# A change to a kernel

A Trainium2 kernel in Tile. Each change is traced through the code before it is run; then its result is given, and at the end why.

## The inputs

From the reference program:

~~~python
D_MODEL = 1024
BATCH = 1
SEQ = 256
DEPTH = 1
HEAD_DIM = 64
ROPE_DIM = HEAD_DIM // 4
ROPE_THETA = 500000.0
DIFF_HEADS = 4
DIFF_V_DIM = 2 * HEAD_DIM
NSA_HEADS = 8
NSA_KV_HEADS = 2
NSA_GROUP = NSA_HEADS // NSA_KV_HEADS
N_BRANCH = 3
CMP_BLOCK = 32
CMP_STRIDE = 16
CMP_HIDDEN = 4 * HEAD_DIM
SEL_BLOCK = 64
SEL_TOP_N = 16
WINDOW = 512
D_FF = 2816
Q_BLOCK = 128
SEL_Q_CHUNK = 64
MIX_WIDTH = DIFF_HEADS * DIFF_V_DIM + NSA_HEADS * HEAD_DIM
IN_SIZES = (DIFF_HEADS * 2 * HEAD_DIM, DIFF_HEADS * 2 * HEAD_DIM, DIFF_HEADS * DIFF_V_DIM,
            NSA_HEADS * HEAD_DIM) + (NSA_KV_HEADS * HEAD_DIM,) * 6 + (NSA_HEADS * N_BRANCH,)
IN_WIDTH = sum(IN_SIZES)
EPS = 1e-6
NEG_INF = -1e30
FORCE_SCORE = 1e9
DEPTH_2 = 2
ATTN_HEADS = 16
ATTN_KV_HEADS = 4
ATTN_GROUP = ATTN_HEADS // ATTN_KV_HEADS
ATTN_HEAD_DIM = 64
ATTN_Q_DIM = ATTN_HEADS * ATTN_HEAD_DIM
ATTN_KV_DIM = ATTN_KV_HEADS * ATTN_HEAD_DIM
ATTN_IN_DIM = ATTN_Q_DIM + 2 * ATTN_KV_DIM
WINDOW_2 = 128
def setup_inputs(seed=0):
    out = dict(first_inputs(seed))
    for name, value in second_inputs(seed + 1).items():
        if name != "x":
            out[name + "_2"] = value
    return out
def setup_inputs(seed=0):
    import zlib
    import numpy as np
    out = dict(_drawn_inputs(seed))
    spreads = {}
    factors = {'lambda_k1': 8.0,
     'lambda_q2': 8.0,
     'cmp_pe_k': 8.0,
     'attn_q_gain_2': 7.648,
     'attn_k_gain_2': 8.0,
     'gdn_norm_2': 3.486,
     'ffn_conv_b_2': 5.572,
     'attn_sinks_2': 8.0}
    for name, (base, spread) in spreads.items():
        noise = np.random.default_rng([zlib.crc32(name.encode()), seed]).standard_normal(out[name].shape)
        drawn = base * np.exp(spread * noise) if base else spread * noise
        out[name] = jnp.asarray(drawn.astype(out[name].dtype))
    for name, factor in factors.items():
        out[name] = (out[name] * factor).astype(out[name].dtype)
    return out
~~~

## The kernel

This version passes the check below. Parts that the changes do not touch are left out, as marked.

~~~python
import numpy as np
from contextlib import ExitStack
import concourse.bass as bass
import concourse.tile as tile
from concourse import mybir
from concourse._compat import with_exitstack
F32 = mybir.dt.float32
BF16 = mybir.dt.bfloat16
F32R = mybir.dt.float32r
I32 = mybir.dt.int32
AF = mybir.ActivationFunctionType
OP = mybir.AluOpType
AX = mybir.AxisListType
PSUM = bass.MemoryType.PSUM
DRAM = bass.MemoryType.DRAM
LAG = 4
NRAW = 3
NBIG = 14
U = 1.3
LEAD = 8
NORM = 8.0
EPS = 1e-6
MAGIC = 1597463007.0
BIG = 1e30
INV_FREQ = [1.0, 0.1939227432012558, 0.03760603070259094, 0.007292664609849453,
            0.0014142135623842478, 0.00027424818836152554, 5.3182957344688475e-05,
            1.0313385246263351e-05]
def split_bits(v, bits):
    m, e = np.frexp(v)
    hi = np.ldexp(np.round(m * 2.0 ** bits), int(e) - bits)
    return float(hi), v - hi
def host_consts():
    p = np.arange(128)
    cols, at = [], {}
    def put(name, a):
        a = np.asarray(a, np.float32).reshape(128, -1)
        at[name] = (sum(c.shape[1] for c in cols), a.shape[1])
        cols.append(a)
    put("idn", np.eye(128))
    causal = np.where(p[None, :] <= p[:, None], 0.0, -BIG)
    put("cm", np.concatenate([np.zeros((128, 128)), causal], 1))
    put("wm", np.concatenate([np.where(p[None, :] > p[:, None], 0.0, -BIG), causal], 1))
    t = np.arange(2)[None, :, None] * 128 + p[:, None, None]
    c = np.arange(16)[None, None, :]
    ok = (c * 16 + 31 <= t) & (c < 15)
    put("cv", ok)
    put("cn", np.where(ok, 0.0, -BIG))
    pos = np.arange(256, dtype=np.float32)
    ang = pos[:, None] * np.asarray(INV_FREQ, np.float32)[None, :]
    for name, f in (("cos", np.cos), ("sin", np.sin)):
        a = f(ang).astype(np.float32)
        a = np.concatenate([a, a], 1).reshape(2, 128, 16).transpose(1, 0, 2)
        put(name, a)
    put("inv", np.broadcast_to(np.asarray(INV_FREQ, np.float32), (128, 8)))
    put("pos_e", np.where(p[None, :] < p[:, None], 0.0, BIG))
    put("neg_et", np.where(p[None, :] >= p[:, None], 0.0, -BIG))
    for b in (16, 32, 64):
        s, d = p[:, None], p[None, :]
        m = (s // (2 * b) == d // (2 * b)) & (s // b % 2 == 0) & (d // b % 2 == 1)
        put(f"lv{b}", np.where(m, -1.0, 0.0) + np.eye(128))
    put("tri", (p[:, None] <= p[None, :]))
    y = np.arange(2)[None, :, None]
    s = np.arange(16)[None, None, :]
    put("bm", np.where((p[:, None, None] // 16 % 2 == y) & (s < p[:, None, None] % 16), -1.0, 0.0))
    put("ym", p[:, None] % 2 == np.arange(2)[None, :])
    put("mb", np.where(p[:, None] // 16 == np.arange(8)[None, :], 0.5, 0.0))
    return np.ascontiguousarray(np.concatenate(cols, 1)), at
class Kern:
    def __init__(self, ctx, tc, ins, at, out):
        self.tc, self.nc, self.i, self.out = tc, tc.nc, ins, out
        nc = self.nc
        def pool(n, b, **k):
            return ctx.enter_context(tc.tile_pool(name=n, bufs=b, **k))
        self.per = pool("per", 1)
        self.raw = pool("raw", NRAW)
        self.wk = pool("wk", 2)
        self.w2k = dict(ws=4, wp=2, wt=2, wa=2)
        self.sm = pool("sm", 2)
        self.big = pool("big", NBIG)
        self.ps = pool("ps", 2, space=PSUM)
        self.dr = pool("dr", 1, space=DRAM)
        self.units, self.gains, self.pend = {}, {}, set()
        self.ahead = LAG
        self.x = [self.per.tile([128, 1024], F32, name=f"x{t}") for t in range(2)]
        for t in range(2):
            nc.sync.dma_start(self.x[t], ins["x"][0, t * 128:t * 128 + 128, :])
        cst = self.per.tile([128, ins["consts"].shape[1]], F32, name="cst")
        nc.sync.dma_start(cst, ins["consts"])
        self.c = {n: cst[:, o:o + w] for n, (o, w) in at.items()}
        self.idn = self.c["idn"]
        self.xTh = self.per.tile([128, 8, 256], F32R, name="xTh")
        self.xTl = self.per.tile([128, 8, 256], F32R, name="xTl")
    def slot(self, name, dt=F32):
        return self.big.tile([128, 2048], dt, name=name, tag="big")
    def work(self, tag, *sh):
        t = self.wk.tile([128, 512], F32, name=tag, bufs=self.w2k[tag])
        if not sh:
            return t
        pat = " ".join("abcd"[:len(sh)])
        n = int(np.prod(sh))
        return t[:, :n].rearrange(f"p ({pat}) -> p {pat}", **dict(zip("abcd", sh))) if len(sh) > 1 else t[:, :n]
    def bank(self, tag, k=None):
        q = self.ps.tile([128, 512], F32, name=tag, bufs=4)
        return q if k is None else q.rearrange("p (k n) -> p k n", k=k)
    def unit(self, W, k0, nk, c0, ncol, rows=None, shared=False):
        key = (W.tensor.name, W.offset, k0, c0)
        if shared:
            self.pend ^= {key}
        if key in self.units:
            return self.units[key]
        nc = self.nc
        n = nk * ncol
        raw = self.raw.tile([128, 1024], F32, name="raw")
        def v(t):
            return t[:, :n].rearrange("p (k c) -> p k c", c=ncol)
        if rows is None:
            nc.sync.dma_start(v(raw), W[k0 * 128:(k0 + nk) * 128, c0:c0 + ncol]
                              .rearrange("(k p) c -> p k c", p=128))
        else:
            for j, r in enumerate(rows):
                nc.sync.dma_start(raw[j * 64:j * 64 + 64, :ncol], W[r:r + 64, c0:c0 + ncol])
        u = self.slot("u", F32R)
        hi, lo = u[:, :1024], u[:, 1024:]
        nc.scalar.copy(hi[:, :n], raw[:, :n])
        nc.vector.tensor_tensor(lo[:, :n], raw[:, :n], hi[:, :n], op=OP.subtract)
        self.units[key] = (v(hi), v(lo))
        return self.units[key]
    def gain(self, g):
        key = (g.tensor.name, g.offset)
        if key not in self.gains:
            t = self.wk.tile([128, 1024], F32, name="gb")
            self.nc.sync.dma_start(t, g[None, :].to_broadcast([128, 1024]))
            self.gains[key] = t
        return self.gains[key]
    def bcast_load(self, pool, name, src, n):
        t = pool.tile([128, n], F32, name=name)
        self.nc.sync.dma_start(t, src[None, :].to_broadcast([128, n]))
        return t
    def split(self, hi, lo, src):
        self.nc.scalar.copy(hi, src)
        self.nc.vector.tensor_tensor(lo, src, hi, op=OP.subtract)
    def mm3(self, out, xh, xl, wh, wl, first, last):
        mm = self.nc.tensor.matmul
        mm(out, xh, wh, start=first, stop=False)
        mm(out, xh, wl, start=False, stop=False)
        mm(out, xl, wh, start=False, stop=last)
    def rsqrt1(self, s, inv, post=1.0):
        g = self.nc.gpsimd
        c = post / inv ** 0.5
        y = self.sm.tile([128, 1], F32, name="ry")
        h = self.sm.tile([128, 1], F32, name="rh")
        p = self.sm.tile([128, 1], F32, name="rp")
        g.tensor_scalar(y.bitcast(I32), s.bitcast(I32), -0.5, MAGIC + np.log2(c) * 2.0 ** 23,
                        op0=OP.mult, op1=OP.add)
        g.tensor_scalar(h, s, -0.5 / c ** 2, None, op0=OP.mult)
        for _ in range(3):
            g.tensor_scalar(p, y, y[:, 0:1], h[:, 0:1], op0=OP.mult, op1=OP.mult)
            g.tensor_scalar(y, p, 1.5, y[:, 0:1], op0=OP.add, op1=OP.mult)
        return y
    def rsqrtn(self, ss, inv, eps):
        g = self.nc.gpsimd
        n = ss.shape[1]
        a, y, p = (self.sm.tile([128, n], F32, name=f"r{k}{n}") for k in "ayp")
        g.tensor_scalar(a, ss, inv, eps, op0=OP.mult, op1=OP.add)
        g.tensor_scalar(y.bitcast(I32), a.bitcast(I32), -0.5, MAGIC, op0=OP.mult, op1=OP.add)
        g.tensor_scalar(a, a, -0.5, None, op0=OP.mult)
        for _ in range(3):
            g.tensor_tensor(p, y, y, op=OP.mult)
            g.tensor_tensor(p, p, a, op=OP.mult)
            g.tensor_scalar(p, p, 1.5, None, op0=OP.add)
            g.tensor_tensor(y, p, y, op=OP.mult)
        return y
    def row_rsqrt(self, src, post=1.0):
        nc = self.nc
        ss = [self.sm.tile([128, 1], F32, name=f"ss{h}") for h in range(2)]
        junk = self.wk.tile([128, 512], BF16, name="junk", bufs=1)
        for h in range(2):
            nc.scalar.activation(junk, src[h], AF.Square, accum_out=ss[h])
        s = self.sm.tile([128, 1], F32, name="ss")
        nc.gpsimd.tensor_scalar(s, ss[0], ss[1][:, 0:1], EPS * 1024.0, op0=OP.add, op1=OP.add)
        return self.rsqrt1(s, 1.0 / 1024.0, post)
    def prenorm(self, t, g):
        nc = self.nc
        x, gb = self.x[t], self.gain(g)
        xn = self.wk.tile([128, 1024], F32, name="xn")
        sl = [slice(0, 512), slice(512, 1024)]
        r = self.row_rsqrt([x[:, s] for s in sl])
        for s in sl:
            nc.vector.tensor_tensor(xn[:, s], x[:, s], gb[:, s], op=OP.mult)
        for h in range(2):
            nc.vector.tensor_scalar(xn[:, sl[h]], xn[:, sl[h]], r[:, 0:1], None, op0=OP.mult)
            q = self.transposes([xn[:, (h * 4 + j) * 128:(h * 4 + j + 1) * 128] for j in range(4)])
            self.split(self.xTh[:, h * 4:h * 4 + 4, t * 128:t * 128 + 128],
                       self.xTl[:, h * 4:h * 4 + 4, t * 128:t * 128 + 128], q)
    def transposes(self, srcs):
        p, n = srcs[0].shape
        q = self.bank("tr")
        v = q[:n, :len(srcs) * p].rearrange("n (k p) -> n k p", p=p)
        for j, s in enumerate(srcs):
            self.nc.tensor.transpose(v[:, j, :], s, self.idn[:p, :p])
        return v
    def post_norm(self, t, q, g, scale):
        nc = self.nc
        gb = self.gain(g)
        y = self.wk.tile([128, 1024], F32, name="xn")
        r = self.row_rsqrt(q, scale)
        sl = [slice(0, 512), slice(512, 1024)]
        for h in range(2):
            nc.vector.tensor_tensor(y[:, sl[h]], q[h], gb[:, sl[h]], op=OP.mult)
        for h in range(2):
            nc.vector.scalar_tensor_tensor(self.x[t][:, sl[h]], y[:, sl[h]], r[:, 0:1],
                                           self.x[t][:, sl[h]], op0=OP.mult, op1=OP.add)
    def residual(self, t, q):
        for h in range(2):
            xs = self.x[t][:, h * 512:h * 512 + 512]
            self.nc.vector.tensor_tensor(xs, q[h], xs, op=OP.add)
    def linA(self, t, W, c0, ncol, evac):
        q = self.bank("lin")
        nk = 2 if ncol > 128 else 8
        for k0 in range(0, 8, nk):
            wh, wl = self.unit(W, k0, nk, c0, ncol, shared=True)
            for k in range(nk):
                kk = k0 + k
                self.mm3(q[:, :ncol], self.xTh[:, kk, t * 128:t * 128 + 128],
                         self.xTl[:, kk, t * 128:t * 128 + 128], wh[:, k, :], wl[:, k, :],
                         kk == 0, kk == 7)
            if k0 + nk == 8:
                evac(q)
            yield U if nk == 2 else 2 * U
    def linK(self, t, W, kts, hh, hl, fin, rows=None, k_off=0):
        q = [self.bank("lin") for _ in range(2)]
        for n, k in enumerate(kts):
            wh, wl = self.unit(W, k + k_off, 1, 0, 1024, rows(k) if rows else None, shared=True)
            xh, xl = (z[k // 8][:, k % 8, t * 128:t * 128 + 128] for z in (hh, hl))
            for h in range(2):
                s = slice(h * 512, h * 512 + 512)
                self.mm3(q[h], xh, xl, wh[:, 0, s], wl[:, 0, s], n == 0, n == len(kts) - 1)
            if n == len(kts) - 1:
                fin(t, q)
            yield U
    def linB(self, W, ct):
        v = self.bank("lin", 2)
        mm = self.nc.tensor.matmul
        for k0 in (0, 4):
            wh, wl = self.unit(W, k0, 4, ct * 128, 256)
            for j in range(2):
                for k in range(4):
                    kk = k0 + k
                    a, b = wh[:, k, j * 128:j * 128 + 128], wl[:, k, j * 128:j * 128 + 128]
                    xh, xl = self.xTh[:, kk, :], self.xTl[:, kk, :]
                    kw = dict(skip_group_check=True)
                    mm(v[:, j, :], a, xh, start=(kk == 0 and j == 0), stop=False, **kw)
                    mm(v[:, j, :], a, xl, start=False, stop=False, **kw)
                    mm(v[:, j, :], b, xh, start=False, stop=(kk == 7), **kw)
        return v
    def conv(self, acc, g, taps, bias):
        nc, n = self.nc, len(taps)
        if bias is None:
            nc.scalar.activation(acc, g, AF.Copy, scale=taps[-1])
        else:
            nc.scalar.activation(acc, g, AF.Identity, bias=bias, scale=taps[-1])
        for d in range(1, n):
            nc.vector.scalar_tensor_tensor(acc[:, d:], g[:, :256 - d], taps[n - 1 - d], acc[:, d:],
                                           op0=OP.mult, op1=OP.add)
    def columns(self, name, rows):
        n = sum(r.shape[0] for r in rows)
        a = self.work("wa", 128)
        o = 0
        for r in rows:
            self.nc.sync.dma_start(a[o:o + r.shape[0], :], r)
            o += r.shape[0]
        q = self.transposes([a[:n, :]])
        c = self.per.tile([128, n], F32, name=name)
        self.nc.scalar.copy(c, q[:, 0, :])
        return c
    def ffn_setup(self):
        i = self.i
        self.fcv = [self.columns(f"cv{l}", [i["ffn_conv_2"][l].rearrange("k (c p) -> (k c) p", p=128),
                                            i["ffn_conv_b_2"][l].rearrange("(c p) -> c p", p=128)])
                    for l in range(2)]
    def glu_lead(self, t, st):
        if "uT" not in st:
            st["uT"] = self.slot("uT").rearrange("p (k n) -> p k n", k=8)
        for c0 in range(0, LEAD * 128, 512):
            def evac(q, c0=c0):
                tmp = self.work("wa")
                self.nc.scalar.copy(tmp, q)
                p = self.transposes([tmp[:, j * 128:j * 128 + 128] for j in range(4)])
                self.nc.scalar.copy(st["uT"][:, c0 // 128:c0 // 128 + 4, t * 128:t * 128 + 128], p)
            yield from self.linA(t, st["Wu"], c0, 512, evac)
    def glu_both(self, st):
        nc = self.nc
        hh, hl = st["hh"], st["hl"] = [], []
        setups = st.get("setups", [])
# ... lines 295 to 315 left out
    def glu(self, t, st):
        yield from self.glu_lead(t, st)
        yield lambda: self.glu_both(st)
        yield from self.linK(t, st["Wd"], range(st["FF"] // 128), st["hh"], st["hl"], st["fin"])
    def rope(self, q, d, cos, sin):
# ... lines 321 to 323 left out
        a = self.wk.tile([128, 128], F32, name="ra")[:, :n]
        b = self.wk.tile([128, 128], F32, name="rb")[:, :n]
# ... lines 326 to 336 left out
    def scores(self, lhs, rhs, nk):
        v = self.bank("tr")[:, :len(lhs) * nk].rearrange("p (h k) -> p h k", k=nk)
        for j, (a, b) in enumerate(zip(lhs, rhs)):
            self.nc.tensor.matmul(v[:, j, :], a, b, start=True, stop=True)
        return v
    def softmax(self, q, mask, sink=None):
# ... lines 343 to 345 left out
        mx, nm, rs, r = (self.sm.tile([128, 4], F32, name=n, bufs=4) for n in ("mx", "nm", "rs", "rr"))
# ... lines 347 to 357 left out
        if sink is not None:
            es = self.sm.tile([128, 4], F32, name="es")
# ... lines 360 to 364 left out
    def probsT(self, s):
        H, nk = s.shape[1:]
        nb = nk // 128
        p = self.transposes([s[:, h, b * 128:b * 128 + 128] for b in range(nb) for h in range(H)])
        o = self.work("wp", nb * H, 128)
        self.nc.any.tensor_copy(o, p)
        return o.rearrange("p (b h) n -> p b h n", b=nb)
    def pipelined(self, items, depth=2):
        q = []
        for start, finish in items:
            q.append((finish, start()))
            yield 1.5
            if len(q) >= depth:
                f, a = q.pop(0)
                f(a)
                yield 1.2
        for f, a in q:
            f(a)
            yield 1.2
    def kv_bank(self, t, qT, kT, v, on, nk, mask, first, last, sink=None, gate=None):
        nc = self.nc
        def start():
            s, r = self.softmax(self.scores(qT, [kT] * len(qT), nk), mask, sink)
            if gate is not None:
                nc.vector.tensor_tensor(r[:, :len(qT)], r[:, :len(qT)], gate, op=OP.mult)
            return s, r
        def finish(a):
            s, r = a
            for j in range(len(qT)):
                nc.vector.tensor_scalar(s[:, j, :], s[:, j, :], r[:, j:j + 1], None, op0=OP.mult)
            pT = self.probsT(s)
            for kb in range(nk // 128):
                nc.tensor.matmul(on(), v[kb], pT[:, kb], start=(first and kb == 0),
                                 stop=(last and kb == nk // 128 - 1), skip_group_check=True)
        return start, finish
    def mix_setup(self):
# ... lines 401 to 406 left out
        sm = self.sm.tile([128, 2], F32, name="lsum")
        nc.vector.tensor_reduce(sm, pr, axis=AX.X, op=OP.add)
        nc.scalar.activation(sm, sm, AF.Exp)
        self.lam = self.per.tile([128, 1], F32, name="lam")
# ... lines 411 to 413 left out
        self.w2 = self.per.tile([128, 2, 2, 64], F32, name="w2")
# ... lines 415 to 418 left out
    def split_slots(self, st):
        for n in ("mh", "ml"):
            st[n] = [self.slot(n, F32R).rearrange("p (k n) -> p k n", k=8)]
# ... lines 422 to 425 left out
        def take(*sh):
            nonlocal o, cur
            n = int(np.prod(sh))
            if o + n > 2048:
                cur, o = tiles.pop(0), 0
            v = cur[:, o:o + n]
            o += n
            return v.rearrange("p (a b) -> p a b", a=sh[0]) if len(sh) == 2 else v
        return take
    def mix_alloc(self, st):
        take = self.carve([self.slot(f"mx{k}") for k in range(3)])
        st["qdT"] = [take(4, 128) for _ in range(2)]
        st["kdT"] = take(4, 256)
        st["dv"] = [take(512) for _ in range(2)]
        st["nqT"] = [take(4, 128) for _ in range(2)]
        st["kT"] = [take(256) for _ in range(2)]
        st["v"] = [[take(128) for _ in range(2)] for _ in range(2)]
        st["gate"] = [take(8, 3) for _ in range(2)]
        st["vcB"] = take(8, 64)
        self.split_slots(st)
        st["kcvc"] = self.dr.tile([256, 256], F32, name="kcvc")
    def mixer(self, t, st):
# ... lines 448 to 450 left out
        W = i["w_in"][0]
# ... lines 452 to 455 left out
        def heads(dst_of):
            def evac(q):
                d = self.work("wa")
                nc.scalar.copy(d, q)
                self.rope(q.rearrange("p (h d) -> p h d", d=64), d.rearrange("p (h d) -> p h d", d=64), cos, sin)
                p = self.transposes([d[:, j * 128:j * 128 + 128] for j in range(4)])
                nc.any.tensor_copy(dst_of, p)
            return evac
        def ev_dv(q):
            nc.scalar.copy(st["dv"][t], q)
        def ev_nq(q):
            d = self.work("wa")
            dv = d.rearrange("p (i g d) -> p g i d", i=4, g=2)
            qv = q.rearrange("p (g i d) -> p g i d", g=2, i=4)
            nc.scalar.copy(dv, qv)
            self.rope(qv, dv, cos, sin)
            p = self.transposes([d[:, j * 128:j * 128 + 128] for j in range(4)])
            nc.any.tensor_copy(st["nqT"][t], p)
        def kv_branch(q, b):
            d = self.wk.tile([128, 128], F32, name="kr")
            nc.scalar.copy(d, q[:, 0:128])
            self.rope(q[:, 0:128].rearrange("p (h d) -> p h d", d=64), d.rearrange("p (h d) -> p h d", d=64), cos, sin)
            p = self.transposes([d])
            nc.any.tensor_copy(st["kT"][b][:, ts], p[:, 0, :])
            nc.scalar.copy(st["v"][b][t], q[:, 128:256])
        def ev_4(q):
            d = self.work("wa", 256)
            nc.scalar.copy(d, q[:, 0:256])
            nc.sync.dma_start(st["kcvc"][ts, :], d)
            kv_branch(q[:, 256:512], 0)
        def ev_5(q):
            kv_branch(q[:, 0:256], 1)
            g = st["gate"][t]
            nc.scalar.activation(g, q[:, 256:280].rearrange("p (h b) -> p h b", b=3), AF.Tanh, scale=0.5)
            nc.vector.tensor_scalar(g, g, 0.5, 0.5, op0=OP.mult, op1=OP.add)
        def rows(k):
            return None if k < 4 else (512 + (k - 4) * 64, 768 + (k - 4) * 64)
        def proj(*chunks):
            for c0, ev in chunks:
                yield from self.linA(t, W, c0, min(512, 2840 - c0), ev)
        def spare():
            if t == 1:
                yield 6.0
                yield from self.compress(st)
        yield from proj((2048, ev_4))
        yield from merge(spare(), self.mix_rest(t, st, proj, heads, ev_dv, ev_nq, ev_5, nk, mask, rows))
    def mix_rest(self, t, st, proj, heads, ev_dv, ev_nq, ev_5, nk, mask, rows):
        ts = slice(t * 128, t * 128 + 128)
        yield from proj((0, heads(st["qdT"][t])), (512, heads(st["kdT"][:, :, ts])), (1024, ev_dv))
        yield from merge(self.diff(t, st, nk, mask), proj((1536, ev_nq), (2560, ev_5)))
        out = self.linK(t, self.i["w_out"][0], range(8), st["mh"], st["ml"], st["fin"], rows)
        yield from self.nsa(t, st, nk, mask)
        yield from out
    def diff(self, t, st, nk, mask):
# ... lines 510 to 513 left out
            def start():
                pr = []
                for m in range(2):
                    rw = slice(m * 64, m * 64 + 64)
                    q = self.scores([st["qdT"][t][rw, h0 + j, :] for j in range(hg)],
                                    [st["kdT"][rw, h0 + j, :nk] for j in range(hg)], nk)
                    pr.append(self.softmax(q, mask))
                return pr
# ... lines 522 to 541 left out
        ss = self.sm.tile([128, 4], F32, name="mx", bufs=4)
# ... lines 543 to 557 left out
        def on(g, h0):
            def get():
                if not box:
                    box.append(self.bank("lin"))
                return box[0][g * 64:g * 64 + 64, h0 * 128:(h0 + hg) * 128]
            return get
# ... lines 564 to 580 left out
    def compress(self, st):
        nc, i = self.nc, self.i
        blk = self.slot("blk")
        nc.gpsimd.memset(blk[:64], 0.0)
        kc = st["kcvc"]
        for a in range(2):
# ... lines 587 to 591 left out
        bT = self.wk.tile([128, 16, 64], F32, name="xn")
# ... lines 593 to 599 left out
        for a, n in enumerate(("cmp_k_w1", "cmp_v_w1")):
            for k0 in range(0, 16, 4):
                raw = self.raw.tile([128, 1024], F32, name="raw")
# ... lines 603 to 626 left out
        kb = self.sm.tile([128, 32], F32, name="kcB", bufs=1)
# ... lines 628 to 639 left out
    def cmp(self, t, st, on):
# ... lines 641 to 645 left out
        s = self.wk.tile([128, 8, 16], F32, name="kr")
        cn, cv = (self.c[n][:, None, t * 16:t * 16 + 16].to_broadcast([128, 8, 16]) for n in ("cn", "cv"))
        m, r = (self.sm.tile([128, 8], F32, name=n) for n in ("cmx", "cmr"))
# ... lines 649 to 660 left out
        pT = self.wk.tile([128, 128], F32, name="kr")
# ... lines 662 to 665 left out
    def swa_setup(self):
# ... lines 667 to 670 left out
        pi = self.sm.tile([128, 2], I32, name="pos_i")
        nc.sync.dma_start(pi, i["positions_2"][0].rearrange("(t p) -> p t", p=128))
        pf = self.sm.tile([128, 2], F32, name="pos_f")
        nc.vector.tensor_copy(pf, pi)
        sh = [128, 2, 8]
        a, k = (self.sm.tile(sh, F32, name=n) for n in ("ang", "angk"))
# ... lines 677 to 686 left out
        hp = self.sm.tile([128, 1], F32, name="halfpi")
        nc.vector.memset(hp, float(np.pi / 2))
        ab = self.sm.tile(sh, F32, name="anga")
        nc.vector.scalar_tensor_tensor(ab, a, -1.0, a, op0=OP.mult, op1=OP.max)
        self.cs2 = self.per.tile([128, 2, 2, 16], F32, name="cs2")
# ... lines 692 to 694 left out
    def swa(self, t, st):
# ... lines 696 to 703 left out
        W = i["attn_w_in_2"][0]
        cos, sin = self.cs2[:, 0, t, :], self.cs2[:, 1, t, :]
        def normed(q, H, g):
            sq = self.work("wa", H, 64)
            ss = self.sm.tile([128, H], F32, name=f"hs{H}")
            nc.scalar.activation(sq, q, AF.Square)
            nc.vector.tensor_reduce(ss, sq, axis=AX.X, op=OP.add)
            r = self.rsqrtn(ss, 1.0 / 64.0, EPS)
            nc.vector.tensor_tensor(sq, q, g[:, None, :].to_broadcast([128, H, 64]), op=OP.mult)
            nc.vector.tensor_tensor(sq, sq, r[:, :, None].to_broadcast([128, H, 64]), op=OP.mult)
            return sq
        def ev_q(ch):
            def evac(q):
                n = normed(q.rearrange("p (h d) -> p h d", d=64), 8, self.qg)
                d = self.work("wt")
                dv = d.rearrange("p (i g d) -> p g i d", i=4, g=2)
                nv = n.rearrange("p (g i) d -> p g i d", g=2)
                nc.scalar.copy(dv, nv)
                self.rope(nv, dv, cos, sin)
                p = self.transposes([d[:, j * 128:j * 128 + 128] for j in range(4)])
                nc.any.tensor_copy(st["qT"][t][:, ch * 4:ch * 4 + 4, :], p)
            return evac
        def ev_kv(q):
            nc.scalar.copy(st["v"][t], q[:, 256:512])
            n = normed(q[:, 0:256].rearrange("p (h d) -> p h d", d=64), 4, self.kg)
            d = self.work("wt")
            dv = d[:, :256].rearrange("p (h d) -> p h d", d=64)
            nc.scalar.copy(dv, n)
            self.rope(n, dv, cos, sin)
            p = self.transposes([d[:, j * 128:j * 128 + 128] for j in range(2)])
            nc.any.tensor_copy(st["kT"][:, :, ts], p)
        def rows(k):
            p, j = divmod(k, 4)
            return ((8 * p + j) * 64, (8 * p + 4 + j) * 64)
# ... lines 738 to 747 left out
        def on(g, h0):
            def get():
                if not box:
                    box.append(self.bank("lin"))
                return box[0][g * 64:g * 64 + 64, h0 * 128:(h0 + hg) * 128]
            return get
# ... lines 754 to 767 left out
    def gdn_setup(self):
        nc, i = self.nc, self.i
        self.dtb = self.bcast_load(self.per, "dtb", i["gdn_dt_bias_2"][0], 16)
        self.nal = self.bcast_load(self.per, "nal", i["gdn_a_log_2"][0], 16)
        nc.scalar.activation(self.nal, self.nal, AF.Exp)
        nc.vector.tensor_scalar(self.nal, self.nal, -1.0, None, op0=OP.mult)
        self.gnb = self.bcast_load(self.per, "gnb", i["gdn_norm_2"][0], 128)
        self.gcv = self.columns("gcv", [i["gdn_conv_2"][0].rearrange("k (c p) -> (k c) p", p=128)])
    def gdn_alloc(self, st):
        st["gcD"] = [self.dr.tile([16, 128], F32, name=f"gcD{z}") for z in range(2)]
        for n in ("beta", "gc", "eg", "sc", "kq", "oh", "ol", "sz", "M", "Q"):
            st[n] = {}
    def gdn_slots(self, st, hf):
        z = self.slot("sz")
        st["sz"][hf] = [z[:, :1024], z[:, 1024:]]
        for n in "MQ":
            st[n][hf] = self.slot(n).rearrange("p (h n) -> p h n", h=16)
    def gdn_ba(self, t, st, q):
        nc, g = self.nc, self.nc.gpsimd
        def sm(n):
            return self.sm.tile([128, 16], F32, name=n, bufs=2)
# ... lines 789 to 818 left out
        gT = self.wk.tile([128, 128], F32, name="kr")
# ... lines 820 to 822 left out
    def lin_z(self, t, st, ch):
        nc = self.nc
        def evac(q):
            th = self.work("wa")
            nc.scalar.activation(th, q, AF.Tanh, scale=0.5)
            nc.vector.scalar_tensor_tensor(th, th, 1.0, q, op0=OP.add, op1=OP.mult)
            d = st["sz"][ch // 2][t][:, (ch % 2) * 512:(ch % 2) * 512 + 512]
            nc.vector.tensor_tensor(d.rearrange("p (h d) -> p h d", d=128), th.rearrange("p (h d) -> p h d", d=128),
                                    self.gnb[:, None, :].to_broadcast([128, 4, 128]), op=OP.mult)
        yield from self.linA(t, self.i["gdn_w_in_2"][0], 4096 + ch * 512, 512, evac)
    def gdn(self, t, st):
        i = self.i
        if "gcD" not in st:
            self.gdn_alloc(st)
            self.gdn_slots(st, 0)
        yield from self.linA(t, i["gdn_w_in_2"][0], 6144, 32, lambda q: self.gdn_ba(t, st, q))
        yield from self.lin_z(t, st, 0)
        self.gdn_decay(t, st, 0)
        yield lambda: self.gdn_both(st)
        self.gdn_gate(t, st, 1)
        yield from self.linK(t, i["gdn_w_out_2"][0], range(8), st["oh"][1], st["ol"][1], st["fin"], k_off=8)
    def gdn_conv_pair(self, ct):
        nc, cv = self.nc, self.gcv
        g = self.linB(self.i["gdn_w_in_2"][0], ct)
        a = self.work("ws", 2, 256)
        th = self.work("ws", 2, 256)
        for j in range(2):
            self.conv(a[:, j, :], g[:, j, :], [cv[:, k * 32 + ct + j:k * 32 + ct + j + 1] for k in range(4)], None)
        nc.scalar.activation(th, a, AF.Tanh, scale=0.5)
        return a, th
    def gdn_kq(self, st, hf):
        kq = st["kq"][hf] = self.slot("kq").rearrange("p (h n) -> p h n", h=8)
        for n, base in ((0, 8), (4, 0)):
            for c in range(0, 4, 2):
                a, th = self.gdn_conv_pair(base + hf * 4 + c)
                self.nc.vector.scalar_tensor_tensor(kq[:, n + c:n + c + 2, :], th, 1.0, a, op0=OP.add, op1=OP.mult)
                yield 4 * U
# ... lines 860 to 874 left out
        def core(hf):
            yield from self.gdn_keys(st, hf)
            yield from self.gdn_base(st, hf)
        def lag(g):
            yield 4 * U
            yield from g
        def z(*chs):
            def tile_z(t):
                for ch in chs:
                    yield from self.lin_z(t, st, ch)
            return merge(tile_z(0), lag(tile_z(1)))
        def then(*gs):
            for g in gs:
                yield from g
        def out_a():
            yield from merge(*(lag(g) if t else g for t, g in enumerate(
                self.linK(t, i["gdn_w_out_2"][0], range(8), st["oh"][0], st["ol"][0], self.residual)
                for t in range(2))))
        def gate_a():
            for t in range(2):
                self.gdn_gate(t, st, 0)
                yield 4.0
        def decay_b():
            self.gdn_slots(st, 1)
            for t in range(2):
                self.gdn_decay(t, st, 1)
                yield 6.0
# ... lines 902 to 908 left out
    def gdn_v0(self, st):
        yield 8.0
    def gdn_decay(self, t, st, hf):
        nc = self.nc
        gr = self.wk.tile([128, 8, 128], F32, name="xn")
        nc.sync.dma_start(gr, st["gcD"][t][None, hf * 8:hf * 8 + 8, :].to_broadcast([128, 8, 128]))
        for name, mask, sg in (("M", "pos_e", -1.0), ("Q", "neg_et", 1.0)):
            e = st[name][hf][:, t * 8:t * 8 + 8, :]
            for h in range(8):
                nc.vector.scalar_tensor_tensor(e[:, h, :], gr[:, h, :], st["gc"][t][:, hf * 8 + h:hf * 8 + h + 1],
                                               self.c[mask], op0=OP.subtract, op1=OP.add)
            nc.scalar.activation(e, e, AF.Exp, scale=sg)
    def gdn_keys(self, st, hf):
        nc, g = self.nc, self.nc.gpsimd
        kq = st["kq"][hf]
        M, Q = st["M"][hf], st["Q"][hf]
        st["kt"] = self.wk.tile([128, 4, 128], F32, name="kt", bufs=1)
        for t in range(2):
            ts = slice(t * 128, t * 128 + 128)
            ss = self.sm.tile([128, 8], F32, name="kqs", bufs=2)
            for z in range(2):
                p = self.transposes([kq[:, z * 4 + j, ts] for j in range(4)])
                junk = self.wk.tile([128, 512], BF16, name="junk", bufs=1)
# ... lines 932 to 936 left out
            rd = self.sm.tile([128, 2, 8], F32, name="rd", bufs=4)
# ... lines 938 to 941 left out
            brk, b2, bv, ng, q2 = (self.sm.tile([128, 8], F32, name=f"gs{n}", bufs=4) for n in range(5))
# ... lines 943 to 964 left out
    def gdn_base(self, st, hf):
        nc = self.nc
        M = st["M"][hf]
        st["X", hf] = X0 = self.slot("X0").rearrange("p (h n) -> p h n", h=16)
        nc.gpsimd.memset(X0, 0.0)
        mx = self.work("wa", 16, 32)
        bm = self.c["bm"].rearrange("p (y s) -> p y s", y=2)
# ... lines 972 to 978 left out
        nb = self.wk.tile([128, 16, 16], F32, name="nb", bufs=1)
        nc.vector.tensor_tensor(nb.rearrange("p c s -> p s c"), tr[:, :, 0, :], tr[:, :, 1, :], op=OP.add)
        tb = self.wk.tile([128, 256], F32, name="tb", bufs=1)
        nc.gpsimd.memset(tb, 0.0)
        nc.gpsimd.memset(tb[:, 0:256:17], 1.0)
        T = tb.rearrange("p (i k) -> p i k", k=16)
        tmp = self.work("wp", 256)
# ... lines 986 to 1004 left out
    def gdn_merges(self, st, hf):
        nc = self.nc
        M, X0 = st["M"][hf], st["X", hf]
        def rows(f):
            for gq in range(4):
                f(gq, slice(gq * 4, gq * 4 + 4))
                yield 1.6
        for lv in (16, 32, 64):
            T_, Y = {}, {}
            def tr(gq, s):
                T_[gq] = self.work("wt", 4, 128)
                nc.any.tensor_copy(T_[gq], self.transposes([X0[:, gq * 4 + j, :] for j in range(4)]))
            def ys(gq, s):
                p = self.bank("tr", 4)
                for j in range(4):
                    nc.tensor.matmul(p[:, j, :], M[:, gq * 4 + j, :], X0[:, gq * 4 + j, :], start=True, stop=True)
                Y[gq] = self.work("wp", 4, 128)
                nc.vector.tensor_tensor(Y[gq], p, self.c[f"lv{lv}"][:, None, :].to_broadcast([128, 4, 128]), op=OP.mult)
            def xs(gq, s):
                p = self.bank("tr", 4)
                for j in range(4):
                    nc.tensor.matmul(p[:, j, :], T_[gq][:, j, :], Y[gq][:, j, :], start=True, stop=True)
                nc.scalar.copy(X0[:, s, :], p)
# ... lines 1028 to 1032 left out
    def gdn_apply(self, st, hf):
        nc = self.nc
        X0, Q, kt, kq, ro_ = st["X", hf], st["Q"][hf], st["kt"], st["kq"][hf], st["ro", hf]
        S1 = self.wk.tile([128, 8, 128], F32, name="xn")
        for t in range(2):
            ro, sc = ro_[t], st["sc"][t, hf]
            ts = slice(t * 128, t * 128 + 128)
            for q in range(2):
                hs = slice(q * 4, q * 4 + 4)
                X = X0[:, (t * 2 + q) * 4:(t * 2 + q) * 4 + 4, :]
# ... lines 1043 to 1084 left out
            ss = self.sm.tile([128, 8], F32, name="oss", bufs=2)
            junk = self.wk.tile([128, 512], BF16, name="junk", bufs=1)
            for h in range(8):
                nc.scalar.activation(junk[:, :128], ro[:, h, :], AF.Square, accum_out=ss[:, h:h + 1])
            g = nc.gpsimd
            f = self.sm.tile([128, 8], F32, name="of", bufs=4)
            g.tensor_tensor(ss, ss, sc["q2"], op=OP.mult)
# ... lines 1092 to 1108 left out
    def prog(self, t, stages):
        for st in stages:
            self.prenorm(t, st["pre"])
            yield NORM
            yield from st["run"](t, st)
        self.nc.sync.dma_start(self.out[0, t * 128:t * 128 + 128, :], self.x[t])
    def build(self, upto=99):
        i = self.i
        def post(g, scale):
            return lambda t, q: self.post_norm(t, q, g, scale)
        def swiglu(n):
            return dict(run=self.glu, pre=i[n + "_norm_pre"][0], Wg=i[n + "_w_gate"][0], Wu=i[n + "_w_up"][0],
                        Wd=i[n + "_w_down"][0], FF=2816, fin=post(i[n + "_norm_post"][0], 0.5))
        def cglu(l):
            up = i["ffn_w_up_2"][l]
            return dict(run=self.glu, pre=i["ffn_norm_2"][l], Wg=up[:, 0:3072], Wu=up[:, 3072:6144],
                        Wd=i["ffn_w_down_2"][l], FF=3072, fin=self.residual, conv=l)
# ... lines 1126 to 1132 left out
        stages[0]["setups"] = [self.mix_setup, self.swa_setup, self.ffn_setup, self.gdn_setup]
        drive(self.prog(0, stages), self.prog(1, stages), LAG * U, lambda: len(self.pend) <= self.ahead)
def merge(*gens):
    live = [[0.0, n, g] for n, g in enumerate(gens)]
# ... lines 1137 to 1150 left out
def drive(g0, g1, lag, room):
    gens, clock, at = (g0, g1), [0.0, lag], [None, None]
    while at != ["end", "end"]:
        free = [n for n in range(2) if at[n] is None]
        if not free:
            for _ in at[0]():
                pass
            clock, at = [0.0, lag], [None, None]
            continue
        n = min(free, key=lambda k: (clock[k], k))
        if len(free) == 2 and not room():
            n = 1
        r = next(gens[n], "end")
        if isinstance(r, (int, float)):
            clock[n] += r
        else:
            at[n] = r
@with_exitstack
def tile_two_blocks(ctx, tc, ins, at, out, upto=99):
    Kern(ctx, tc, ins, at, out).build(upto)
_INS = ['x', 'ff1_norm_pre', 'ff1_w_gate', 'ff1_w_up', 'ff1_w_down', 'ff1_norm_post', 'mix_norm_pre', 'w_in',
# ... lines 1172 to 1177 left out
def kernel(**inputs):
# ... lines 1179 to 1183 left out
    for name in _INS + ["consts"]:
        a = consts if name == "consts" else np.ascontiguousarray(inputs[name])
        arrays[f"in_{name}_dram"] = a
        ins[name] = nc.dram_tensor(f"in_{name}_dram", a.shape, mybir.dt.from_np(a.dtype), kind="ExternalInput").ap()
    out = nc.dram_tensor("out_0_dram", (1, 256, 1024), F32, kind="ExternalOutput").ap()
# ... lines 1189 to 1193 left out
~~~

## The check

Each version is built for the chip and then run in the instruction-level simulator with its race detector on. The run must end, and the outputs must be finite and agree with the reference within bounds. A version can fail by a data race, a semaphore race, a deadlock, NaN or inf, wrong values, a read of memory that it has not written, or a refusal by the build. The simulator fills memory that was never written with NaN and refuses most reads of bytes that still belong to an earlier tile. Tile gives a tile its slot at its first write; tiles of one tag take their slots in the order in which the code first writes them, while other ready work may be reordered; a deadlock over slots is found when the kernel is built.

## Change 1, to the kernel above

~~~diff
--- before.py
+++ after.py
@@ -13,7 +13,7 @@
 AX = mybir.AxisListType
 PSUM = bass.MemoryType.PSUM
 DRAM = bass.MemoryType.DRAM
-LAG = 4
+LAG = 5
 NRAW = 3
 NBIG = 14
 U = 1.3
@@ -91,7 +91,10 @@
         self.xTh = self.per.tile([128, 8, 256], F32R, name="xTh")
         self.xTl = self.per.tile([128, 8, 256], F32R, name="xTl")
     def slot(self, name, dt=F32):
-        return self.big.tile([128, 2048], dt, name=name, tag="big")
+        t = self.big.tile([128, 2048], dt, name=name, tag="big")
+        if name != "u":
+            self.nc.gpsimd.memset(t[:, 0:1].bitcast(F32), 0.0)
+        return t
     def work(self, tag, *sh):
         t = self.wk.tile([128, 512], F32, name=tag, bufs=self.w2k[tag])
         if not sh:
~~~

### Trace

1. Hunks, in order.
 - `LAG = 4` becomes 5. It feeds `self.ahead = LAG` and the `LAG * U` argument of `drive`: clock lag 5.2 becomes 6.5, and the pending limit 4 becomes 5.
 - `slot()` now writes column 0 of every tag-`big` tile not named `"u"` with a Pool memset of 0.0 through an F32 bitcast. Shape [128, 1]; 14 slots of 8 KiB each. No pool grows.

2. Is the memset legal? The target is SBUF, one 4-byte element on each of 128 partitions, at a tile start. The Trainium skill's SBUF page requires starts at a multiple of the element size, which holds. F32R and F32 are both four bytes, and Pool may write SBUF. `rsqrt1` bitcasts in the same style. F32R slots (`mh`, `ml`) get one F32-typed column that the later data writes replace; whether the builder objects to a superseded F32 writer of an F32R matmul operand is not printed. Open, small.

3. Can the zero land over real data? The memset is issued inside `slot()`, before any caller holds the tile, so each data write to column 0 comes later in code. `blk` gets the one-column write and then `memset(blk[:64], 0.0)`, both on Pool. Tile's write-after-write tracking orders the other writers on overlapping bytes. Closed by `return t` following the memset.

4. What changes in slot timing? A named tile now takes its slot at the `slot()` call. `mix_alloc` claims mx0..mx2, mh and ml together, five slots, where mh and ml previously waited until their data. `gdn_slots` claims sz, M and Q together. The question is whether more than 14 tiles are live in code order.

5. Pending units. `drive` blocks program 0 once `len(self.pend) <= self.ahead` is false. With 5 pending it may step once more, giving 6. In `linK` one `unit` is taken per yield, in `linA` likewise. First trips after a joint part: program 0 runs at clocks 0, 1.3, 2.6, 3.9, 5.2 and possibly at the tie near 6.5; six pending, then program 1 is forced.

6. Down projection of a GLU: `z[k // 8]` with FF = 2816 (22 blocks) or 3072 (24) gives three hh and three hl tiles, six. Six plus six pending units is 12, below 14. In `glu_both`, uT plus six plus a `linB` unit is about 8; its own claims are left out.

7. Does the next stage claim five slots while hh/hl live? With 24 blocks, program 0 ends `linK` at clock 31.2 and `yield NORM` takes it to 39.2. Program 1 issues its last block at 6.5 + 23 * 1.3 = 36.4 and runs `fin` there, before program 0 resumes into `mixer` or `gdn`. Since 6.5 < 8.0 the six tiles have had their last access in code order. Closed by `yield NORM` before `st["run"]`.

8. Mixer count: five named, six pending, plus `blk`, gives 12. `compress` has left-out lines that may take a further tile; two remain. In the following `glu_lead`, uT joins the old mixer tiles: 5 + 1 + 6 = 12. GDN opening: sz, M, Q plus six is 9. Inside `gdn_both`, `lag(g)` uses a fixed `4 * U`, unaffected by LAG; there the only visible early claim is sz of half 1, since `decay_b` calls `gdn_decay` immediately after `gdn_slots`. The joint total there is in lines left out.

9. Does a longer lead break t = 0's use of compressed keys? `spare()` calls `compress` only at t = 1, while t = 0's `nsa` presumably reads its result. Program 0 enters `nsa` after 4 + 12 + 8 = 24 units; six pending at most means program 1 has taken at least 18, well beyond the 4 units before `ev_4`. By clocks, 31.2 - 6.5 - 5.2 leaves about 19.5 for the 6.0 wait and `compress`. The margin shrinks by 1.3; `merge`, `nsa` and the costs inside `compress` are left out, so no failure is shown.

10. Gains: the `gb` tag has two buffers. At the stage boundary the post gain and the next pre gain are live, two; program 1 finishes the former before a third load. Transposed inputs are split by t, so program 0's earlier `prenorm` touches only its own columns.

11. Weighing: no printed line exceeds 14 live tiles; the highest formed totals are 12, with the GDN joint part and `compress` unseen. A slot deadlock there is the chief risk, then a missed `compress` ordering, then a builder objection to the bitcast write. The riskiest new access is the early claim of mh and ml, closed by the finished `linK` under `yield NORM`. The forecast is a pass, with moderate confidence.

Verdict before the run: it passes the check (chance of passing: 60 in 100).

### Result

The version passed the check.

## Why change 1 passed

A near version was refused by the build:

~~~text
AssertionError: memset: ap has dtype dt.float32r, which MEMSET cannot write (the compiler back end fails NEFF generation with NCC_IXCG864, an ISA check); memset a float32 bitcast of the access pattern instead, ap.bitcast(dt.float32), which fills it with the constant's float32 bits (a float32r matmul truncates the low 12 mantissa bits of whatever the tile holds)
  line 1137, in build: drive(self.prog(0, stages), self.prog(1, stages), LAG * U, lambda: len(self.pend) <= self.ahead)
  line 1159, in drive: for _ in at[0]():
  line 303, in glu_both: z.append(self.slot(n, F32R).rearrange("p (k n) -> p k n", k=8))
  line 96, in slot: self.nc.gpsimd.memset(t[:, 0:1], 0.0)
~~~

From that version to this one:

~~~diff
--- before.py
+++ after.py
@@ -14,5 +14,5 @@
 PSUM = bass.MemoryType.PSUM
 DRAM = bass.MemoryType.DRAM
-LAG = 8
+LAG = 5
 NRAW = 3
 NBIG = 14
@@ -94,5 +94,5 @@
         t = self.big.tile([128, 2048], dt, name=name, tag="big")
         if name != "u":
-            self.nc.gpsimd.memset(t[:, 0:1], 0.0)
+            self.nc.gpsimd.memset(t[:, 0:1].bitcast(F32), 0.0)
         return t
     def work(self, tag, *sh):
~~~

The easiest place to break is the memset that now runs in `slot()` for every tile not named `"u"`. Several of those are F32R, among them `mh`, `ml` and the tiles made by `z.append(self.slot(n, F32R)` in `glu_both`. `self.nc.gpsimd.memset(t[:, 0:1].bitcast(F32), 0.0)` keeps it legal. The rule comes from the message: MEMSET cannot write dtype float32r, while a float32 bitcast is accepted. The near version wrote `t[:, 0:1]` directly and stopped at the `glu_both` call, the first failing F32R slot. It also had `LAG = 8`, but the build ended while still tracing, so its slot use was not tested (not run).

The zero cannot stay over real data: it is issued before `return t`, so callers' writes come later in code, and Tile orders overlapping writes.

The other risk is slots. The memset claims a slot at the call, and `LAG = 5` lets up to six shared units wait. The printed counts reach 12 of `NBIG = 14`, and after a GLU `yield NORM` (8.0 against a lag of 6.5) lets program 1 finish its `linK` before program 0 claims the next stage's slots. That the joint GDN part also fits is shown by the passing build, not by printed lines.

On a chip. No chip run of this version is shown, and a pass in the simulator leaves that open.

The trace in hindsight. The forecast was right. Steps 2, 3 and 7 decided it: a legal F32 bitcast, the zero before the data, and old tiles finished before new claims. One clause of step 8 is false: sz of half 1 is not the only visible early claim in the joint GDN part, since `gdn_kq` also calls `self.slot("kq")` before `gdn_conv_pair` takes its units through `linB`, where `kq` used to be first written after them. Recounted: lag 6.5, six pending units, 36.4 against 39.2, totals of 12, and 24 units before `nsa` all hold. Step 2 left open whether the builder objects to an F32 writer on an F32R tile; for this memset the pass settles that it does not, and the message shows the danger was the opposite, the F32R write without the bitcast. Step 2 named only `mh` and `ml`; the message adds `glu_both`. Steps 6, 8 and 9 rested partly on left-out lines of `glu_both`, `compress`, `merge` and `nsa`; the pass settles their slot and ordering doubts for the check.

To carry over. When a memset is added to a helper that returns tiles of several dtypes, check the dtype of every caller's tile: MEMSET cannot write a float32r access pattern, while a float32 bitcast of it is accepted. Where that first write comes earlier than before, recount the live slots from the call.
